# A change to a kernel

A Trainium2 kernel in raw Bass. Each change is traced through the code before it is run; then its result is given, and at the end why.

## The inputs

From the reference program:

~~~python
D_MODEL = 1024
BATCH = 1
SEQ = 256
DEPTH = 1
C_CONV = D_MODEL
K_CONV = 31
HEAD_DIM = 64
N_HEADS = D_MODEL // HEAD_DIM
N_KV_HEADS = N_HEADS // 8
GROUP = N_HEADS // N_KV_HEADS
WINDOW = 128
Q_BLOCK = 128
N_EXPERTS = 32
TOP_K = 4
D_FF = D_MODEL
SWIGLU_LIMIT = 7.0
SWIGLU_ALPHA = 1.702
MOE_BLOCK = 128
EPS = 1e-5
N_GLU = 2 * C_CONV
N_Q = N_HEADS * HEAD_DIM
N_KV = N_KV_HEADS * HEAD_DIM
N_GATE = 2 * D_MODEL
N_IN = N_GLU + N_Q + 2 * N_KV + N_GATE
kernel_name = "hybrid_conformer_swa_sink_alibi_moe"
_drawn_inputs = setup_inputs
def setup_inputs(seed: int = 0) -> dict:
    key = jax.random.key(seed)
    ks = jax.random.split(key, 26)
    f = jnp.float32
    nrm = lambda k, shape, s: jax.random.normal(k, shape, f) * s
    D, F, E = D_MODEL, D_FF, N_EXPERTS
    return {
        "x": nrm(ks[0], (BATCH, SEQ, D), 1.0),
        "g_mix": 1.0 + nrm(ks[1], (D,), 0.05),
        "w_in": nrm(ks[2], (D, N_IN), D ** -0.5),
        "b_in": nrm(ks[3], (N_IN,), 0.02),
        "conv_w": nrm(ks[4], (K_CONV, C_CONV), K_CONV ** -0.5),
        "conv_b": nrm(ks[5], (C_CONV,), 0.02),
        "conv_ln_g": 1.0 + nrm(ks[6], (C_CONV,), 0.05),
        "conv_ln_b": nrm(ks[7], (C_CONV,), 0.02),
        "w_conv_out": nrm(ks[8], (C_CONV, D), C_CONV ** -0.5),
        "b_conv_out": nrm(ks[9], (D,), 0.02),
        "attn_sinks": nrm(ks[10], (N_HEADS,), 0.5),
        "w_attn_out": nrm(ks[11], (N_Q, D), N_Q ** -0.5),
        "b_attn_out": nrm(ks[12], (D,), 0.02),
        "w_out": nrm(ks[13], (D, D), D ** -0.5),
        "g_ffn": 1.0 + nrm(ks[14], (D,), 0.05),
        "w_router": nrm(ks[15], (D, E), D ** -0.5),
        "b_router": nrm(ks[16], (E,), 0.01),
        "w_gate": nrm(ks[17], (E, D, F), D ** -0.5),
        "b_gate": nrm(ks[18], (E, F), 0.02),
        "w_up": nrm(ks[19], (E, D, F), D ** -0.5),
        "b_up": nrm(ks[20], (E, F), 0.02),
        "w_down": nrm(ks[21], (E, F, D), F ** -0.5),
        "b_down": nrm(ks[22], (E, D), 0.02),
        "g_final": 1.0 + nrm(ks[23], (D,), 0.05),
    }
def setup_inputs(seed=0):
    import zlib
    import numpy as np
    out = dict(_drawn_inputs(seed))
    spreads = {}
    factors = {'conv_ln_b': 3.074, 'b_gate': 6.501, 'b_up': 8.0, 'b_down': 6.139}
    for name, (base, spread) in spreads.items():
        noise = np.random.default_rng([zlib.crc32(name.encode()), seed]).standard_normal(out[name].shape)
        drawn = base * np.exp(spread * noise) if base else spread * noise
        out[name] = __import__('jax').numpy.asarray(drawn.astype(out[name].dtype))
    for name, factor in factors.items():
        out[name] = (out[name] * factor).astype(out[name].dtype)
    return out
~~~

## The kernel

This version passes the check below. Parts that the changes do not touch are left out, as marked.

~~~python
import concourse.bass as bass
from concourse import mybir
from contextlib import ExitStack
P = 128
D = 1024
T = 256
TT = T // P
C = D // P
KTAPS = 31
HD = 64
NH = 16
NE = 32
TOPK = 4
CAP = 64
EPS = 1e-5
LIMIT = 7.0
ALPHA = 1.702
SCALE = HD ** -0.5
SLOPES = [2.0 ** (-8.0 * (h + 1) / NH) for h in range(NH)]
NEG = -1e30
EXTRA = T * TOPK // CAP - 1
PASSES = T // CAP
NBLK = NE + EXTRA
SLOTS = 12
PIECE = 2048
COLS = PIECE // C
KPP = PIECE // D
N_GLU, N_Q, N_KV = 2 * D, D, 2 * 2 * HD
GLU_COLS = [off + COLS * i for i in range(D // COLS) for off in (0, D)]
IN_COLS = GLU_COLS + [N_GLU + COLS * i for i in range((N_Q + N_KV + 2 * D) // COLS)]
NZ = len(IN_COLS)
N_GLUP = len(GLU_COLS)
N_QP = N_Q // COLS
KV_PIECE = N_GLUP + N_QP
GATE0 = KV_PIECE + 1
NO = D // COLS
NW = D // (P * KPP)
# ... lines 38 to 40 left out
FRONT = WOUT0 + NW
MPE = 3 * NW
MORE = 8
MSLOTS = SLOTS + MORE
CYCLE = 5
assert CYCLE * MPE % MSLOTS == 0
VEC = {}
# ... lines 48 to 50 left out
    VEC[_name] = (_row, _n // P)
    _row += _n // P
VROWS = _row
def build(nc, t_in, out):
    f32, bf16, i32 = mybir.dt.float32, mybir.dt.bfloat16, mybir.dt.int32
    ALU = mybir.AluOpType
    ACT = mybir.ActivationFunctionType
    X = mybir.AxisListType.X
    ctx = ExitStack()
    with ctx:
        def sb(name, shape, dt=f32):
            return ctx.enter_context(nc.sbuf_tensor(name, shape, dt))
        def sem(name):
            return ctx.enter_context(nc.semaphore(name))
        ring = sb("ring", [P, SLOTS, PIECE])
        x = sb("x_tok", [P, TT, D])
        xh = sb("x_normed", [P, TT, D])
        hT = sb("hT", [P, C, T])
        u = sb("u_padded", [P, C, KTAPS - 1 + T])
        cv = sb("conv_out", [P, C, T])
        gates = sb("gates", [P, 2 * C, T])
        qT = sb("qT", [P, C, T])
        kpad = sb("kT_zero_padded", [P, 4, T])
        vT = sb("vT", [P, T])
        v = sb("v_tok", [P, TT, P])
        attn = sb("attention_work", [P, 9 * 4 * P])
        sc = attn[:, 0:6 * 4 * P].rearrange("p (b j s) -> p b j s", b=2, j=4)
        pt = attn[:, 6 * 4 * P:].rearrange("p (k s) -> p k s", k=3)
        vrows = attn[0:VROWS, 0:P]
        cw = attn[:, P:P + C * KTAPS].rearrange("p (c k) -> p c k", c=C)
        spare = sb("spare_piece", [P, PIECE])
        sigb = sb("glu_sigmoid", [P, 2, 2, T])
        vecs = sb("vectors", [P, VROWS])
        rows_d = sb("conv_w_rows_then_biases", [2 * NE, D])
        cwrows = rows_d[0:KTAPS, :]
        ident = sb("ident", [P, P])
        ident4 = sb("four_idents", [P, NE])
        ones = sb("ones", [P, P])
        ones_h = sb("ones_bf16", [P, P], bf16)
        before = sb("strictly_before", [P, P], bf16)
# ... lines 91 to 114 left out
        def over(t, off, *dims):
            flat = t[:].rearrange("p a b -> p (a b)") if len(t.shape) == 3 else t[:]
            n = 1
            for d in dims:
                n *= d
            ap = flat[:, off:off + n]
            if len(dims) == 2:
                ap = ap.rearrange("p (a b) -> p a b", a=dims[0])
            if len(dims) == 3:
                ap = ap.rearrange("p (a b c) -> p a b c", a=dims[0], b=dims[1])
            return ap
# ... lines 126 to 135 left out
        more = [spare[:], over(hT, 0, PIECE), over(u, 0, PIECE), attn[:, 0:PIECE], attn[:, PIECE:2 * PIECE],
                over(qT, 0, PIECE), over(gates, 0, PIECE), x[:].rearrange("p t d -> p (t d)")]
# ... lines 138 to 152 left out
        tab2 = over(gates, 1536, EXTRA, (PASSES - 1) * NE)
        rel = over(kpad, 0, PASSES - 1, NE)
        pos, blockno, eids, zero96, enum = (over(kpad, 96, 96), over(kpad, 192, EXTRA), over(kpad, 208, EXTRA),
                                            over(kpad, 224, 96), over(kpad, 320, NE))
        bank = [ctx.enter_context(nc.psum_tensor(f"bank{i}", [P, 512], f32)) for i in range(8)]
        Y = [[bank[2 * t + h] for h in range(2)] for t in range(TT)]
        A, B, G, DN = bank[4], bank[5], bank[6], bank[7]
        ROUTER_BANKS = ((0, 1), (2, 7))
        x_loaded = [sem(f"x_loaded{t}") for t in range(TT)]
        vecs_loaded, small_loaded, k_swapped = sem("vecs_loaded"), sem("small_loaded"), sem("k_swapped")
        bgu_loaded, bdown_loaded, gfin_loaded, out_stored = sem("bgu_loaded"), sem("bdown_loaded"), sem("gfin_loaded"), sem("out_stored")
        moe_full = [sem(f"moe_full{i}") for i in range(MSLOTS)]
        further_full = [sem(f"further_full{i}") for i in range(MPE)]
        slot_full = [sem(f"slot_full{i}") for i in range(SLOTS)]
        piece_done = sem("piece_done")
        consts = sem("consts")
        u_zero, u_ready = sem("u_zero"), sem("u_ready")
        squares, squares_dve, stds = sem("squares"), sem("squares_dve"), sem("stds")
        z_out, gates_on = sem("z_out"), sem("gates_on")
        ln_sq, ln_std, ln_sig = sem("ln_sq"), sem("ln_std"), sem("ln_sig")
        exps, pt_out, ot_out = sem("exps"), sem("pt_out"), sem("ot_out")
        vecsT, cwT, xTp = sem("vecsT"), sem("cwT"), sem("xTp")
        vtr, s_done, pt_done, pv_done, ln_mean, ln_var = (sem("vtr"), sem("s_done"), sem("pt_done"), sem("pv_done"),
                                                          sem("ln_mean"), sem("ln_var"))
        hfT_done, logit_done, rank_done = sem("hfT_done"), sem("logit_done"), sem("rank_done")
        dve = sem("dve_step")
        vecs_out, cw_out, xh_ready, hT_ready, v_out = sem("vecs_out"), sem("cw_out"), sem("xh_ready"), sem("hT_ready"), sem("v_out")
        taps = sem("taps")
        s_masked, p_ready = sem("s_masked"), sem("p_ready")
        ln_cen, ln_z, silu_ready, sums_ready = sem("ln_cen"), sem("ln_z"), sem("silu_ready"), sem("sums_ready")
        residual_done, k_zeroed = sem("residual_done"), sem("k_zeroed")
        mean_out, ident4_ready, parts_done, parts_out = sem("mean_out"), sem("ident4_ready"), sem("parts_done"), sem("parts_out")
        logits_out, x_added, bdown_used = sem("logits_out"), sem("x_added"), sem("bdown_used")
        y_out, mixed_ready, xnew_ready = sem("y_out"), sem("mixed_ready"), sem("xnew_ready")
        hfT_ready, le_ready, member_ready, weights_ready, wT_out = (sem("hfT_ready"), sem("le_ready"), sem("member_ready"),
                                                                sem("weights_ready"), sem("wT_out"))
        le_exp, rstd_ready, cnt_out = sem("le_exp"), sem("rstd_ready"), sem("cnt_out")
        n_ready, ov_ready, ov_step = sem("n_ready"), sem("ov_ready"), sem("ov_step")
        sel_ready, gathered, xg_out, xT_done, xT_ready = sem("sel_ready"), sem("gathered"), sem("xg_out"), sem("xT_done"), sem("xT_ready")
        selw_ready, swT_done, swT_out = sem("selw_ready"), sem("swT_done"), sem("swT_out")
        gmin_ready, sig_ready, act_steps, act_ready = sem("gmin_ready"), sem("sig_ready"), sem("act_steps"), sem("act_ready")
        actT_done, actT_out, yb_out = sem("actT_done"), sem("actT_out"), sem("yb_out")
        y_done, gain_on, ysum_ready, ysum_ready2 = sem("y_done"), sem("gain_on"), sem("ysum_ready"), sem("ysum_ready2")
        def vec(name, c, rows=slice(0, P)):
            return vecs[rows, VEC[name][0] + c:VEC[name][0] + c + 1]
        def by_cols(n):
            return ring[:, n % SLOTS, :].rearrange("p (c n) -> p c n", c=C)
        def by_rows(n):
            return ring[:, n % SLOTS, :].rearrange("p (k n) -> p k n", k=KPP)
        def arrived(eng, n, later=0):
            eng.wait_ge(slot_full[n % SLOTS], 16 * (n // SLOTS + 1) + 16 * later)
        def moe_slot(m):
            s = m % MSLOTS
            if s < SLOTS:
                return by_rows(FRONT + s)
            return more[s - SLOTS].rearrange("p (k n) -> p k n", k=KPP)
        def blocks(eng, run):
            for r in range(CYCLE):
                run(r, r, 0)
            with eng.Fori(1, NE // CYCLE) as cycle:
                for r in range(CYCLE):
                    run(cycle * CYCLE + r, r, cycle)
            for r in range(NE % CYCLE):
                run(NE // CYCLE * CYCLE + r, r, NE // CYCLE)
        block = ctx.enter_context(nc.Block())
        @block.sync
        def _(sp):
            for t in range(TT):
                sp.dma_start(x[:, t, :], t_in["x"][0, t * P:(t + 1) * P, :]).then_inc(x_loaded[t], 16)
            for name, (row, n) in VEC.items():
                sp.dma_start(vrows[row:row + n, :], t_in[name].rearrange("(c p) -> c p", p=P)).then_inc(vecs_loaded, 16)
            sp.dma_start(cwrows, t_in["conv_w"]).then_inc(vecs_loaded, 16)
            def fetch(n, dst, src):
                if n >= SLOTS:
                    sp.wait_ge(piece_done, n - SLOTS + 1)
                sp.dma_start(dst, src).then_inc(slot_full[n % SLOTS], 16)
            w_in = t_in["w_in"].rearrange("(c p) n -> p c n", p=P)
            for n, col in enumerate(IN_COLS):
                fetch(n, by_cols(n), w_in[:, :, col:col + COLS])
            for first, name in ((CONV0, "w_conv_out"), (ATTN0, "w_attn_out")):
                w = t_in[name].rearrange("(c p) n -> p c n", p=P)
                for i in range(NO):
                    fetch(first + i, by_cols(first + i), w[:, :, COLS * i:COLS * (i + 1)])
            w = t_in["w_out"].rearrange("(i k p) n -> i p k n", p=P, k=KPP)
            for i in range(NW):
                fetch(WOUT0 + i, by_rows(WOUT0 + i), w[i])
            def piece_of(e, j):
                w = t_in[("w_gate", "w_up", "w_down")[j // NW]].rearrange("e (i k p) n -> e i p k n", p=P, k=KPP)
                if isinstance(e, int):
                    return w[e, j % NW]
                return w[bass.ds(e, 1), j % NW].rearrange("a p k n -> p (a k) n")
            def load(m, e, j):
                sp.dma_start(moe_slot(m), piece_of(e, j)).then_inc(moe_full[m % MSLOTS], 16)
            def first_piece(m, free, value):
                sp.wait_ge(free, value)
                load(m, m // MPE, m % MPE)
            load(SLOTS, SLOTS // MPE, SLOTS % MPE)
# ... lines 250 to 259 left out
            first_piece(SLOTS + 6, piece_done, FRONT)
            sp.wait_ge(xh_ready, 2 * TT)
            first_piece(SLOTS + 7, x_added, 1)
            def expert_pieces(b, r, cycle):
                for j in range(MPE):
                    if isinstance(b, int) and b * MPE + j < MSLOTS:
                        continue
                    sp.wait_ge(piece_done, b * MPE + (FRONT + j - MSLOTS + 1))
                    load(r * MPE + j, b, j)
            blocks(sp, expert_pieces)
            sp.wait_ge(n_ready, 1)
            n_blocks = sp.value_load(nblk_i[0:1, 0:1], min_val=NE, max_val=NBLK)
            with sp.If(NE < n_blocks):
                sp.wait_ge(ov_ready, 1)
                sp.wait_ge(piece_done, FRONT + NE * MPE)
                with sp.Fori(NE, NBLK) as b:
                    with sp.If(b < n_blocks):
                        e = sp.value_load(eid_i[0:1, bass.ds(b - NE, 1)], min_val=0, max_val=NE - 1)
                        for j in range(MPE):
                            sp.wait_ge(piece_done, b * MPE + (FRONT + j - MPE + 1))
                            sp.dma_start(moe_slot(j), piece_of(e, j)).then_inc(further_full[j], 16)
            for t in range(TT):
                for h, half_ready in enumerate((ysum_ready, ysum_ready2)):
                    sp.wait_ge(half_ready, t + 1)
                    sp.dma_start(out[0, t * P:(t + 1) * P, h * 512:(h + 1) * 512],
                                 ysum[:, t, h * 512:(h + 1) * 512]).then_inc(out_stored, 16)
            sp.wait_ge(out_stored, 16 * 2 * TT)
        @block.gpsimd
        def _(pool):
            own = [0]
            def step(ins):
                own[0] += 1
                ins.then_inc(consts, 1)
                pool.wait_ge(consts, own[0])
            step(pool.memset(ident[:], 0.0))
            step(pool.affine_select(out=ident[:], in_=ident[:], compare_op=ALU.not_equal, fill=1.0, base=0,
                                    pattern=[[-1, P]], channel_multiplier=1))
            step(pool.memset(eps[:], EPS))
            assert own[0] == 3
            pool.memset(u[:, :, 0:KTAPS - 1], 0.0).then_inc(u_zero, 1)
            pool.memset(kpad[:], 0.0).then_inc(k_zeroed, 1)
            pool.dma_start(sinks[:], t_in["attn_sinks"].partition_broadcast(P)).then_inc(small_loaded, 16)
            pool.dma_start(brt[:], t_in["b_router"].partition_broadcast(P)).then_inc(small_loaded, 16)
            pool.dma_start(wrt[:], t_in["w_router"].rearrange("(c p) e -> p c e", p=P)).then_inc(small_loaded, 16)
            step(pool.memset(ones[:], 1.0))
            step(pool.memset(ones_h[:], 1.0))
            step(pool.memset(before[:], 1.0))
            step(pool.affine_select(out=before[:], in_=before[:], compare_op=ALU.is_gt, fill=0.0, base=0,
                                    pattern=[[1, P]], channel_multiplier=-1))
            step(pool.iota(ndist[:], pattern=[[1, 2 * P]], base=-P, channel_multiplier=-1,
                           allow_small_or_imprecise_dtypes=True))
            step(pool.affine_select(out=ndist[:], in_=ndist[:], compare_op=ALU.is_ge, fill=NEG, base=P,
                                    pattern=[[-1, 2 * P]], channel_multiplier=1))
            step(pool.affine_select(out=ndist[:], in_=ndist[:], compare_op=ALU.is_ge, fill=NEG, base=-1,
                                    pattern=[[1, 2 * P]], channel_multiplier=-1))
            step(pool.iota(iota[:], pattern=[[0, 2], [1, CAP]], base=1, channel_multiplier=0,
                           allow_small_or_imprecise_dtypes=True))
            for rows in (slice(0, NE), slice(NE, 2 * NE)):
                step(pool.iota(epart[rows, :], pattern=[[0, 1]], base=0, channel_multiplier=1,
                               allow_small_or_imprecise_dtypes=True))
            step(pool.memset(rank[:], 0.0))
            step(pool.memset(wts[:], 0.0))
            step(pool.memset(ehot[:], 0.0))
            for rows in (slice(0, NE), slice(NE, 2 * NE)):
                step(pool.affine_select(out=ehot[rows, 0:NE], in_=ehot[rows, 0:NE], compare_op=ALU.not_equal, fill=1.0,
                                        base=0, pattern=[[-1, NE]], channel_multiplier=1))
            pool.wait_ge(u_zero, 1)
            for i in range(N_GLUP // 2):
                pool.wait_ge(z_out, 2 * i + 2)
                pool.tensor_tensor(u[:, 2 * i:2 * i + 2, KTAPS - 1:], u[:, 2 * i:2 * i + 2, KTAPS - 1:],
                                   sigb[:, i % 2], ALU.mult).then_inc(u_ready, 1)
            pool.wait_ge(cwT, 1)
            pool.dma_start(bgate, t_in["b_gate"]).then_inc(bgu_loaded, 16)
            pool.dma_start(bup, t_in["b_up"]).then_inc(bgu_loaded, 16)
            pool.wait_ge(silu_ready, 1)
            pool.dma_start(bdown[0:NE, :], t_in["b_down"]).then_inc(bdown_loaded, 16)
            pool.wait_ge(bdown_used, 1)
            pool.dma_start(gfin, t_in["g_final"].partition_broadcast(P)).then_inc(gfin_loaded, 16)
        @block.scalar
        def _(act):
            act.wait_ge(consts, 3)
            act.preload_act_table(ACT.Sqrt)
            for t in range(TT):
                act.wait_ge(x_loaded[t], 16)
                act.activation(xh[:, t, :], x[:, t, :], ACT.Square, accum_out=ss[:, 0, t:t + 1]).then_inc(squares, 1)
                act.wait_ge(squares, t + 1)
                act.activation(std[:, 0, t:t + 1], ss[:, 0, t:t + 1], ACT.Sqrt, scale=1.0 / D, bias=eps[:, 0:1]).then_inc(stds, 1)
            act.wait_ge(vecs_out, 1)
            def evacuate(n, dst, func=ACT.Identity):
                act.wait_ge(piece_done, n + 1)
                for j in range(2):
                    last = act.activation(dst[j], bank[n % 3][:, j * T:(j + 1) * T], func,
                                          bias=vec("b_in", IN_COLS[n] // P + j))
                return last.then_inc(z_out, 1)
            for i in range(N_GLUP // 2):
                evacuate(2 * i, [u[:, 2 * i + j, KTAPS - 1:] for j in range(2)])
                if i >= 2:
                    act.wait_ge(u_ready, i - 1)
                act.wait_ge(piece_done, 2 * i + 2)
                for j in range(2):
                    last = act.activation(sigb[:, i % 2, j, :], bank[(2 * i + 1) % 3][:, j * T:(j + 1) * T], ACT.Sigmoid,
                                          bias=vec("b_in", IN_COLS[2 * i + 1] // P + j))
                last.then_inc(z_out, 1)
            for i in range(N_QP):
                evacuate(N_GLUP + i, [qT[:, 2 * i + j, :] for j in range(2)])
            act.wait_ge(k_zeroed, 1)
            act.wait_ge(piece_done, KV_PIECE + 1)
            for g in range(2):
                rows = slice(g * HD, (g + 1) * HD)
                act.activation(kpad[rows, 3 * g, :], bank[KV_PIECE % 3][rows, 0:T], ACT.Identity,
                               bias=vec("b_in", IN_COLS[KV_PIECE] // P, rows))
            act.activation(vT[:], bank[KV_PIECE % 3][:, T:2 * T], ACT.Identity,
                           bias=vec("b_in", IN_COLS[KV_PIECE] // P + 1)).then_inc(z_out, 1)
            act.wait_ge(z_out, KV_PIECE + 1)
            for g in range(2):
                act.dma_start(kpad[(1 - g) * HD:(2 - g) * HD, g + 1, :], kpad[g * HD:(g + 1) * HD, 3 * g, :]).then_inc(k_swapped, 16)
            def gate_piece(i):
                evacuate(GATE0 + i, [gates[:, 2 * i + j, :] for j in range(2)])
            def transposed_probs(q):
                if q >= 1:
                    act.wait_ge(pv_done, q)
                for k in range(3):
                    act.wait_ge(pt_done, 3 * q + k + 1)
                    act.activation(pt[:, k, :], bank[6 + k % 2][:], ACT.Copy).then_inc(pt_out, 1)
            def attention_out(q):
                act.wait_ge(pv_done, q + 1)
                for n in range(TT):
                    last = act.activation(oT[:, 2 * q:2 * q + 2, n * P:(n + 1) * P],
                                          bank[6 + n][:, 0:T].rearrange("p (c s) -> p c s", c=2), ACT.Copy)
                last.then_inc(ot_out, 1)
            def exponentials(q):
                act.wait_ge(s_masked, q + 1)
                for j in range(4):
                    for n, (lo, hi) in enumerate(((0, P), (P, 3 * P))):
                        act.activation(sc[:, q % 2, j, lo:hi], sc[:, q % 2, j, lo:hi], ACT.Exp, scale=SCALE,
                                       bias=sneg[:, q % 2, n, j:j + 1], accum_out=ssum[:, q % 2, n, j:j + 1])
                act.activation(ssnk[:, q % 2], ssnk[:, q % 2], ACT.Exp).then_inc(exps, 1)
# ... lines 397 to 410 left out
            act.wait_ge(ln_var, 1)
            act.activation(ln_stds, bank[3][:, 0:T], ACT.Sqrt, scale=1.0 / D, bias=eps[:, 0:1]).then_inc(ln_std, 1)
            attention_out(1)
            transposed_probs(2)
# ... lines 415 to 435 left out
            def copy_xg(k):
                act.wait_ge(gathered, k + 1)
                act.activation(xg, G[:], ACT.Copy).then_inc(xg_out, 1)
            def moe_block(b, then_gather=True):
                act.wait_ge(gmin_ready, b + 1)
                act.activation(sig, gmin, ACT.Sigmoid, scale=ALPHA).then_inc(sig_ready, 1)
                if then_gather:
                    act.wait_ge(act_steps, 2 * b + 1)
                    copy_xg(b + 1)
                act.wait_ge(actT_done, b + 1)
                act.activation(actT, A[:].rearrange("p (k h s) -> p k h s", k=4, h=2), ACT.Copy).then_inc(actT_out, 1)
                act.wait_ge(swT_done, b + 2)
                act.activation(swT, B[:, 0:T].rearrange("p (t s) -> p t s", t=TT), ACT.Copy).then_inc(swT_out, 1)
                act.wait_ge(piece_done, b * MPE + (FRONT + 3 * NW))
                act.activation(yb, DN[:], ACT.Copy).then_inc(yb_out, 1)
# ... lines 451 to 461 left out
            def half_scaled(t):
                act.wait_ge(rstd_ready, 2 + t)
                act.wait_ge(gain_on, 2 * t + 1)
                act.activation(ysum[:, t, 512:], ysum[:, t, 512:], ACT.Copy, scale=rstd[:, 0, t:t + 1]).then_inc(ysum_ready2, 1)
# ... lines 466 to 479 left out
        def _(dv):
            own = [0]
            def step(ins):
                own[0] += 1
                ins.then_inc(dve, 1)
                dv.wait_ge(dve, own[0])
            def normed_x(t):
                dv.wait_ge(stds, t + 1)
                step(dv.reciprocal(rstd[:, 0, t:t + 1], std[:, 0, t:t + 1]))
                dv.tensor_scalar(xh[:, t, :], x[:, t, :], rstd[:, 0, t:t + 1], None, ALU.mult).then_inc(xh_ready, 1)
            normed_x(0)
            normed_x(1)
# ... lines 492 to 495 left out
            for t in range(TT):
                for i in range(2):
                    dv.wait_ge(xTp, 2 * t + i + 1)
                    dv.tensor_tensor(hT[:, 4 * i:4 * i + 4, t * P:(t + 1) * P],
                                     bank[2 * t + i][:].rearrange("p (c s) -> p c s", c=4),
                                     vecs[:, g0 + 4 * i:g0 + 4 * i + 4].unsqueeze(2).to_broadcast([P, 4, P]),
                                     ALU.mult).then_inc(hT_ready, 1)
            dv.wait_ge(consts, 2)
            dv.reduce_sum(ident4[:], ident[:].rearrange("p (g e) -> p e g", e=NE), axis=X).then_inc(ident4_ready, 1)
            cb = VEC["conv_b"][0]
            dv.wait_ge(cwT, 1)
            dv.tensor_copy(cw, bank[7][:, 0:C * KTAPS].rearrange("p (c k) -> p c k", c=C)).then_inc(cw_out, 1)
            dv.wait_ge(small_loaded, 48)
            step(dv.tensor_scalar(sinks8[:], sinks[:], 1.0 / SCALE, None, ALU.mult))
            dv.wait_ge(cw_out, 1)
            with dv.Fori(0, C // 2) as i:
                dv.wait_ge(u_ready, i + 1)
                for k in range(KTAPS):
                    for j in range(2):
# ... lines 515 to 519 left out
                        else:
                            dv.wait_ge(taps, 2 * KTAPS * i + 2 * k + j - 1)
                            ins = dv.scalar_tensor_tensor(dst, src, w, dst, ALU.mult, ALU.add)
                        ins.then_inc(taps, 1)
            dv.wait_ge(taps, C * KTAPS)
            def mask_and_max(q):
                heads = slice(4 * q, 4 * q + 4)
                dv.wait_ge(s_done, q + 1)
                if q == 0:
                    dv.wait_ge(consts, 10)
                if q >= 2:
                    dv.wait_ge(pt_done, 3 * (q - 1))
                for j in range(4):
                    slope = SLOPES[4 * q + j] / SCALE
                    dv.scalar_tensor_tensor(sc[:, q % 2, j, 0:P], ndist[:, P:2 * P], slope,
                                            bank[3][:, j * P:(j + 1) * P], ALU.mult, ALU.add)
                    last = dv.scalar_tensor_tensor(sc[:, q % 2, j, P:3 * P], ndist[:], slope,
                                                   bank[4 + j // 2][:, (j % 2) * T:(j % 2 + 1) * T], ALU.mult, ALU.add)
                step(last)
                dv.reduce_max(smax[:, 0, :], sc[:, q % 2, :, 0:P], axis=X)
                step(dv.reduce_max(smax[:, 1, :], sc[:, q % 2, :, P:3 * P], axis=X))
                snk = sinks8[:, heads].unsqueeze(1).to_broadcast([P, 2, 4])
                step(dv.tensor_tensor(smax[:], smax[:], snk, ALU.max))
                step(dv.tensor_scalar(sneg[:, q % 2], smax[:], -SCALE, None, ALU.mult))
                snk = sinks[:, heads].unsqueeze(1).to_broadcast([P, 2, 4])
                dv.tensor_tensor(ssnk[:, q % 2], sneg[:, q % 2], snk, ALU.add).then_inc(s_masked, 1)
            def divide(q):
                dv.wait_ge(exps, q + 1)
                step(dv.tensor_tensor(ssum[:, q % 2], ssum[:, q % 2], ssnk[:, q % 2], ALU.add))
                step(dv.reciprocal(ssum[:, q % 2], ssum[:, q % 2]))
                for n, (lo, hi) in enumerate(((0, P), (P, 3 * P))):
                    last = dv.tensor_tensor(sc[:, q % 2, :, lo:hi], sc[:, q % 2, :, lo:hi],
                                            ssum[:, q % 2, n, :].unsqueeze(2).to_broadcast([P, 4, hi - lo]), ALU.mult)
                last.then_inc(p_ready, 1)
            def out_piece(k, i):
                n = (CONV0, ATTN0)[k] + i
                dv.wait_ge(piece_done, n + 1)
                dv.wait_ge(gates_on, 1)
                for j in range(2):
                    c = 2 * i + j
                    last = dv.scalar_tensor_tensor(gates[:, k * C + c, :], bank[n % 3][:, j * T:(j + 1) * T],
                                                   vec(("b_conv_out", "b_attn_out")[k], c), gates[:, k * C + c, :],
                                                   ALU.add, ALU.mult)
                last.then_inc(y_out, 1)
            def further_blocks():
                NP = PASSES - 1
                own = [0]
                def step(ins):
                    own[0] += 1
                    ins.then_inc(ov_step, 1)
                    dv.wait_ge(ov_step, own[0])
# ... lines 571 to 581 left out
                step(dv.tensor_tensor(tab, tab, ff.unsqueeze(1).to_broadcast([P, EXTRA, NP * NE]), ALU.mult))
                def picked(dst, values):
                    step(dv.tensor_tensor(tab2, tab, values.unsqueeze(1).to_broadcast([P, EXTRA, NP * NE]), ALU.mult))
                    step(dv.reduce_sum(dst, tab2, axis=X))
# ... lines 586 to 606 left out
            dv.wait_ge(ln_mean, 1)
            dv.tensor_scalar(ln_means, bank[3][:, 0:T], 1.0 / D, None, ALU.mult).then_inc(mean_out, 1)
            dv.wait_ge(mean_out, 1)
            dv.tensor_tensor(cen[:], cv[:], ln_means.unsqueeze(1).to_broadcast([P, C, T]), ALU.subtract).then_inc(ln_cen, 1)
            mask_and_max(1)
# ... lines 612 to 615 left out
            divide(2)
            dv.wait_ge(ln_std, 1)
            step(dv.reciprocal(ln_rstds, ln_stds))
            step(dv.tensor_tensor(cen[:], cen[:], ln_rstds.unsqueeze(1).to_broadcast([P, C, T]), ALU.mult))
# ... lines 620 to 622 left out
            dv.wait_ge(ln_sig, 1)
            dv.tensor_tensor(cen[:], cen[:], sq, ALU.mult).then_inc(silu_ready, 1)
            mask_and_max(3)
            out_piece(0, 0)
# ... lines 627 to 629 left out
            for i in range(NO):
                out_piece(1, i)
                dv.wait_ge(y_out, NO + i + 1)
                dv.tensor_tensor(gates[:, 2 * i:2 * i + 2, :], gates[:, 2 * i:2 * i + 2, :],
                                 gates[:, C + 2 * i:C + 2 * i + 2, :], ALU.add).then_inc(mixed_ready, 1)
            g1 = VEC["g_ffn"][0]
            for t in range(TT):
                for h in range(2):
                    if t == 0 or h == 0:
                        dv.wait_ge(residual_done, t + 1)
                    else:
                        dv.wait_ge(piece_done, FRONT)
# ... lines 642 to 644 left out
                for i in range(2):
                    dv.wait_ge(hfT_done, 2 * t + i + 1)
                    dv.tensor_tensor(hfT[:, 4 * i:4 * i + 4, t * P:(t + 1) * P],
                                     bank[ROUTER_BANKS[t][i]][:].rearrange("p (c s) -> p c s", c=4),
                                     vecs[:, g1 + 4 * i:g1 + 4 * i + 4].unsqueeze(2).to_broadcast([P, 4, P]),
                                     ALU.mult).then_inc(hfT_ready, 1)
                dv.wait_ge(parts_done, t + 1)
                dv.tensor_copy(logit_parts[:, t, :], bank[3][:, t * P:(t + 1) * P]).then_inc(parts_out, 1)
# ... lines 653 to 674 left out
            dv.tensor_copy(member_h[:], member).then_inc(member_ready, 1)
            dv.wait_ge(consts, 18)
            dv.wait_ge(rank_done, 1)
            step(dv.scalar_tensor_tensor(rank[:, :, 0:NE], bank[4][:, 0:TT * NE].rearrange("p (t e) -> p t e", t=TT), 1.0,
                                         member, ALU.add, ALU.mult))
            def select(b):
                if not isinstance(b, int) or b > 0:
                    dv.wait_ge(gathered, b)
                for t in range(TT):
                    last = dv.tensor_scalar(sel[:, t, :], iota[:, 0, :], rank[:, t, bass.ds(b, 1)], None, ALU.is_equal)
                last.then_inc(sel_ready, 1)
            def tokensT(b):
                dv.wait_ge(xT_done, b + 1)
                dv.tensor_scalar(bsel[0:2 * NE, :], ones[0:2 * NE, 0:CAP], ehot[:, bass.ds(b, 1)], None, ALU.mult)
                ge = vecs[:, g1:g1 + C].rearrange("p (h k) -> p k h", h=2).unsqueeze(3).to_broadcast([P, 4, 2, CAP])
                dv.tensor_tensor(xT, G[:].rearrange("p (k h s) -> p k h s", k=4, h=2), ge, ALU.mult).then_inc(xT_ready, 1)
            def moe_block(b, then_gather=True):
                if then_gather:
                    select(b + 1)
# ... lines 694 to 700 left out
                dv.wait_ge(sig_ready, b + 1)
                dv.tensor_tensor(gmin, gmin, sig, ALU.mult).then_inc(act_steps, 1)
                dv.wait_ge(piece_done, b * MPE + (FRONT + 2 * NW))
                dv.tensor_scalar(uclip, B[:], LIMIT, -LIMIT, ALU.min, ALU.max).then_inc(act_steps, 1)
                dv.wait_ge(act_steps, 2 * b + 2)
                dv.scalar_tensor_tensor(hidden, uclip, 1.0, gmin, ALU.add, ALU.mult).then_inc(act_ready, 1)
                if then_gather:
                    tokensT(b + 1)
# ... lines 709 to 714 left out
            dv.tensor_tensor(wts[:, :, 0:NE], le, quota[:, 2, :].unsqueeze(2).to_broadcast([P, TT, NE]),
                             ALU.mult).then_inc(weights_ready, 1)
            dv.wait_ge(cnt_out, 1)
            for k in range(1, PASSES):
                last = dv.tensor_scalar(flag[:, k - 1, :], cnt, float(CAP * k), None, ALU.is_gt)
            step(last)
            step(dv.reduce_sum(nblk_f[:, 0:1], flag.rearrange("p a b -> p (a b)"), axis=X))
            dv.tensor_scalar(nblk_i[:], nblk_f[:, 0:1], float(NE), None, ALU.add).then_inc(n_ready, 1)
            tokensT(0)
            dv.wait_ge(swT_done, 1)
# ... lines 725 to 737 left out
            for t in range(TT):
                dv.wait_ge(y_done, t + 1)
                for h in (1, 0):
                    if h == 0:
                        dv.wait_ge(squares, 2 * TT + 2 * t + 1)
                    cols = slice(h * 512, (h + 1) * 512)
                    dv.tensor_tensor(ysum[:, t, cols], Y[t][h][:], gfin[:, cols], ALU.mult).then_inc(gain_on, 1)
                dv.wait_ge(squares, 2 * TT + 2 * t + 2)
                dv.tensor_tensor(ss[:, 2, t:t + 1], ss[:, 2, t:t + 1], ss[:, 3, t:t + 1], ALU.add).then_inc(squares_dve, 1)
                dv.wait_ge(stds, TT + 2 + t)
                dv.reciprocal(rstd[:, 0, t:t + 1], std[:, 0, t:t + 1]).then_inc(rstd_ready, 1)
                dv.wait_ge(rstd_ready, 2 + t)
                dv.wait_ge(gain_on, 2 * t + 2)
                dv.tensor_scalar(ysum[:, t, 0:512], ysum[:, t, 0:512], rstd[:, 0, t:t + 1], None, ALU.mult).then_inc(ysum_ready, 1)
        @block.tensor
        def _(pe):
            pe.wait_ge(consts, 2)
            def to_columns(src, t, banks, ready, done):
                pe.wait_ge(ready, t + 1)
                for i in range(2):
                    for j in range(4):
                        c = 4 * i + j
                        last = pe.transpose(bank[banks[i]][:, j * P:(j + 1) * P], src[:, t, c * P:(c + 1) * P], ident[:])
                    last.then_inc(done, 1)
            to_columns(xh, 0, (0, 1), xh_ready, xTp)
            pe.wait_ge(vecs_loaded, 16 * (len(VEC) + 1))
            pe.transpose(bank[6][:, 0:VROWS], vrows, ident[0:VROWS, 0:VROWS]).then_inc(vecsT, 1)
            to_columns(xh, 1, (2, 3), xh_ready, xTp)
            for c in range(C):
                last = pe.transpose(bank[7][:, c * KTAPS:(c + 1) * KTAPS], cwrows[:, c * P:(c + 1) * P],
                                    ident[0:KTAPS, 0:KTAPS])
            last.then_inc(cwT, 1)
            pe.wait_ge(hT_ready, 4)
            def project(n, src):
                arrived(pe, n)
                if n >= 3:
                    m = n - 3
                    if m < NZ:
                        pe.wait_ge(z_out, m + 1)
                    else:
                        pe.wait_ge(y_out, m - NZ + 1)
                w = by_cols(n)
                for j in range(2):
                    for c in range(C):
                        last = pe.matmul(bank[n % 3][:, j * T:(j + 1) * T], w[:, c, j * P:(j + 1) * P], src[:, c, :],
                                         start=(c == 0), stop=(c == C - 1))
                last.then_inc(piece_done, 1)
            def scores(q):
                if q == 0:
                    pe.wait_ge(k_swapped, 32)
                else:
                    pe.wait_ge(s_masked, q)
                for n in (1, 0):
                    keys = slice(0, (n + 1) * P)
                    if n == 0 and q == 1:
                        pe.wait_ge(mean_out, 1)
                    if n == 0 and q == 3:
                        pe.wait_ge(ln_std, 1)
                    for j in range(2):
                        dst = bank[3][:, j * T:(j + 1) * T] if n == 0 else bank[4 + j][:]
                        last = pe.matmul(dst, qT[:, 2 * q + j, n * P:(n + 1) * P],
                                         kpad[:, q // 2 * 2:q // 2 * 2 + 2, keys], start=True, stop=True)
                last.then_inc(s_done, 1)
            def turn_probs(q):
                pe.wait_ge(p_ready, q + 1)
                if q >= 1:
                    pe.wait_ge(ot_out, q)
                for k in range(3):
                    if k == 2:
                        pe.wait_ge(pt_out, 3 * q + 1)
                    for j in range(4):
                        last = pe.transpose(bank[6 + k % 2][:, j * P:(j + 1) * P],
                                            sc[:, q % 2, j, k * P:(k + 1) * P], ident[:])
                    last.then_inc(pt_done, 1)
            def attend(q):
                pe.wait_ge(pt_out, 3 * q + 3)
                kv = slice(q // 2 * HD, (q // 2 + 1) * HD)
                for dst, keys, k, start, stop in ((6, 0, 0, True, True), (7, 0, 1, True, False), (7, 1, 2, False, True)):
                    for par in range(2):
                        probs = pt[:, k, :].rearrange("p (c two s) -> p c two s", c=2, two=2)[:, :, par, :]
                        last = pe.matmul(bank[dst][par * HD:(par + 1) * HD, 0:T], v[:, keys, kv], probs,
                                         start=start, stop=stop)
                last.then_inc(pv_done, 1)
            def sum_over_partitions(k, masked, done):
                pe.wait_ge(sums_ready, k + 1)
                pe.wait_ge(s_masked, masked)
                pe.matmul(bank[3][:, 0:T], ones[:], ln_sums, start=True, stop=True).then_inc(done, 1)
            for n in range(GATE0 + 1):
                project(n, hT)
            pe.wait_ge(z_out, GATE0)
            pe.wait_ge(vecs_out, 1)
            for t in range(TT):
                last = pe.transpose(bank[6][:, t * P:(t + 1) * P], vT[:, t * P:(t + 1) * P], ident[:])
            last.then_inc(vtr, 1)
            scores(0)
            for i in range(1, 5):
                project(GATE0 + i, hT)
            sum_over_partitions(0, 1, ln_mean)
            scores(1)
            pe.wait_ge(cw_out, 1)
            pe.wait_ge(v_out, 1)
            turn_probs(0)
            project(GATE0 + 5, hT)
            attend(0)
            scores(2)
# ... lines 843 to 860 left out
            def residual(t, i):
                arrived(pe, WOUT0 + i)
                pe.wait_ge(mixed_ready, i + 1)
                for h in range(2):
                    for k in range(KPP):
                        last = pe.matmul(bank[3 + 2 * t + h][:], gates[:, 2 * i + k, t * P:(t + 1) * P],
                                         by_rows(WOUT0 + i)[:, k, h * 512:(h + 1) * 512],
                                         start=(i == 0 and k == 0), stop=(i == NW - 1 and k == KPP - 1))
                    if t == 1 and h == 0 and i == NW - 1:
                        last.then_inc(residual_done, 1)
                return last
            def router_logits(t):
                pe.wait_ge(hfT_ready, 2 * t + 2)
                for c in range(C):
                    rows = slice(c % 4 * NE, (c % 4 + 1) * NE)
                    last = pe.matmul(bank[3][rows, t * P:(t + 1) * P], wrt[:, c, :], hfT[:, c, t * P:(t + 1) * P],
                                     start=(c < 4), stop=(c >= 4))
                last.then_inc(parts_done, 1)
            def sum_of_parts(t):
                pe.wait_ge(parts_out, t + 1)
                pe.wait_ge(ident4_ready, 1)
                pe.matmul(bank[3][:, T + t * NE:T + (t + 1) * NE], logit_parts[:, t, :], ident4[:],
                          start=True, stop=True).then_inc(logit_done, 1)
            def add_x(t, h):
                return pe.matmul(Y[t][h][:], ident[:], x[:, t, h * 512:(h + 1) * 512], start=True, stop=False)
            for i in range(NW):
                last = residual(0, i)
            last.then_inc(residual_done, 1)
            for i in range(NW):
                last = residual(1, i)
# ... lines 891 to 907 left out
            pe.matmul(bank[4][:, 2 * NE:3 * NE], ones_h[:], member_h[:, 0, :], start=True, stop=False)
            pe.matmul(bank[4][:, 2 * NE:3 * NE], ones_h[:], member_h[:, 1, :], start=False, stop=True).then_inc(rank_done, 1)
            def gather(k):
                pe.wait_ge(sel_ready, k + 1)
                for t in range(TT):
                    for h in range(2):
                        last = pe.matmul(G[h * CAP:(h + 1) * CAP, :], sel[:, t, :], xh[:, t, h * 512:(h + 1) * 512],
                                         start=(t == 0), stop=(t == TT - 1))
                last.then_inc(gathered, 1)
            def tokensT(k):
                pe.wait_ge(xg_out, k + 1)
                for i in range(4):
                    last = pe.transpose(G[:, i * P:(i + 1) * P], xg[:, i * P:(i + 1) * P], ident[:])
                last.then_inc(xT_done, 1)
            def scatter(ends=False):
                for t in range(TT):
                    for h in range(2):
                        rows = slice(h * CAP, (h + 1) * CAP)
                        last = pe.matmul(Y[t][h][:], swT[rows, t, :], yb[rows, :], start=False, stop=ends)
                    if ends:
                        last.then_inc(y_done, 1)
            def product(dst, first, piece, lhs, bias):
                for i in range(NW):
                    j = first + i
# ... lines 932 to 942 left out
            def start_y():
                pe.wait_ge(wT_out, 1)
                pe.wait_ge(bdown_loaded, 16)
                for t in range(TT):
                    for h in range(2):
                        last = pe.matmul(Y[t][h][:], wT[:, t * P:(t + 1) * P], bdown[0:NE, h * 512:(h + 1) * 512],
                                         start=False, stop=False)
                last.then_inc(bdown_used, 1)
            def piece_of_cycle(r, cycle):
                def piece(j):
                    m = r * MPE + j
                    pe.wait_ge(moe_full[m % MSLOTS], cycle * (16 * CYCLE * MPE // MSLOTS) + 16 * (m // MSLOTS + 1))
                    return moe_slot(m)
                return piece
            def piece_of_further(i):
                def piece(j):
                    pe.wait_ge(further_full[j], i * 16 + 16)
                    return moe_slot(j)
                return piece
# ... lines 962 to 1010 left out
_ORDER = ["x", "g_mix", "w_in", "b_in", "conv_w", "conv_b", "conv_ln_g", "conv_ln_b", "w_conv_out", "b_conv_out",
          "attn_sinks", "w_attn_out", "b_attn_out", "w_out", "g_ffn", "w_router", "b_router", "w_gate", "b_gate",
          "w_up", "b_up", "w_down", "b_down", "g_final"]
def kernel(**inputs):
# ... lines 1015 to 1019 left out
    for name in _ORDER:
        a = np.ascontiguousarray(inputs[name])
        arrays[f"in_{name}"] = a
        aps[name] = nc.dram_tensor(f"in_{name}", a.shape, mybir.dt.from_np(a.dtype), kind="ExternalInput").ap()
    out = nc.dram_tensor("out_y", (1, T, D), mybir.dt.float32, kind="ExternalOutput").ap()
# ... lines 1025 to 1028 left out
~~~

## The check

Each version is built for the chip and then run in the instruction-level simulator with its race detector on. The run must end, and the outputs must be finite and agree with the reference within bounds. A version can fail by a data race, a semaphore race, a deadlock, NaN or inf, wrong values, a read of memory that it has not written, or a refusal by the build. The simulator fills memory that was never written with NaN and refuses most reads of bytes that still belong to an earlier tile.

## Change 1, to the kernel above

~~~diff
--- before.py
+++ after.py
@@ -70,7 +70,7 @@
         cv = sb("conv_out", [P, C, T])
         gates = sb("gates", [P, 2 * C, T])
         qT = sb("qT", [P, C, T])
-        kpad = sb("kT_zero_padded", [P, 4, T])
+        kpad = sb("kT_twice", [P, 4, T])
         vT = sb("vT", [P, T])
         v = sb("v_tok", [P, TT, P])
         attn = sb("attention_work", [P, 9 * 4 * P])
@@ -165,7 +165,7 @@
         further_full = [sem(f"further_full{i}") for i in range(MPE)]
         slot_full = [sem(f"slot_full{i}") for i in range(SLOTS)]
         piece_done = sem("piece_done")
-        consts = sem("consts")
+        consts, cw_loaded, s_upper = sem("consts"), sem("cw_loaded"), sem("s_upper")
         u_zero, u_ready = sem("u_zero"), sem("u_ready")
         squares, squares_dve, stds = sem("squares"), sem("squares_dve"), sem("stds")
         z_out, gates_on = sem("z_out"), sem("gates_on")
@@ -180,7 +180,7 @@
         taps = sem("taps")
         s_masked, p_ready = sem("s_masked"), sem("p_ready")
         ln_cen, ln_z, silu_ready, sums_ready = sem("ln_cen"), sem("ln_z"), sem("silu_ready"), sem("sums_ready")
-        residual_done, k_zeroed = sem("residual_done"), sem("k_zeroed")
+        residual_done = sem("residual_done")
         mean_out, ident4_ready, parts_done, parts_out = sem("mean_out"), sem("ident4_ready"), sem("parts_done"), sem("parts_out")
         logits_out, x_added, bdown_used = sem("logits_out"), sem("x_added"), sem("bdown_used")
         y_out, mixed_ready, xnew_ready = sem("y_out"), sem("mixed_ready"), sem("xnew_ready")
@@ -219,9 +219,6 @@
         def _(sp):
             for t in range(TT):
                 sp.dma_start(x[:, t, :], t_in["x"][0, t * P:(t + 1) * P, :]).then_inc(x_loaded[t], 16)
-            for name, (row, n) in VEC.items():
-                sp.dma_start(vrows[row:row + n, :], t_in[name].rearrange("(c p) -> c p", p=P)).then_inc(vecs_loaded, 16)
-            sp.dma_start(cwrows, t_in["conv_w"]).then_inc(vecs_loaded, 16)
             def fetch(n, dst, src):
                 if n >= SLOTS:
                     sp.wait_ge(piece_done, n - SLOTS + 1)
@@ -297,7 +294,6 @@
             step(pool.memset(eps[:], EPS))
             assert own[0] == 3
             pool.memset(u[:, :, 0:KTAPS - 1], 0.0).then_inc(u_zero, 1)
-            pool.memset(kpad[:], 0.0).then_inc(k_zeroed, 1)
             pool.dma_start(sinks[:], t_in["attn_sinks"].partition_broadcast(P)).then_inc(small_loaded, 16)
             pool.dma_start(brt[:], t_in["b_router"].partition_broadcast(P)).then_inc(small_loaded, 16)
             pool.dma_start(wrt[:], t_in["w_router"].rearrange("(c p) e -> p c e", p=P)).then_inc(small_loaded, 16)
@@ -337,6 +333,10 @@
             pool.dma_start(gfin, t_in["g_final"].partition_broadcast(P)).then_inc(gfin_loaded, 16)
         @block.scalar
         def _(act):
+            for name, (row, n) in VEC.items():
+                act.dma_start(vrows[row:row + n, :], t_in[name].rearrange("(c p) -> c p", p=P)).then_inc(vecs_loaded, 16)
+            for lo, hi in ((0, 16), (16, KTAPS)):
+                act.dma_start(cwrows[lo:hi, :], t_in["conv_w"][lo:hi, :]).then_inc(cw_loaded, 16)
             act.wait_ge(consts, 3)
             act.preload_act_table(ACT.Sqrt)
             for t in range(TT):
@@ -362,17 +362,16 @@
                 last.then_inc(z_out, 1)
             for i in range(N_QP):
                 evacuate(N_GLUP + i, [qT[:, 2 * i + j, :] for j in range(2)])
-            act.wait_ge(k_zeroed, 1)
             act.wait_ge(piece_done, KV_PIECE + 1)
             for g in range(2):
                 rows = slice(g * HD, (g + 1) * HD)
-                act.activation(kpad[rows, 3 * g, :], bank[KV_PIECE % 3][rows, 0:T], ACT.Identity,
+                act.activation(kpad[rows, g, :], bank[KV_PIECE % 3][rows, 0:T], ACT.Identity,
                                bias=vec("b_in", IN_COLS[KV_PIECE] // P, rows))
             act.activation(vT[:], bank[KV_PIECE % 3][:, T:2 * T], ACT.Identity,
                            bias=vec("b_in", IN_COLS[KV_PIECE] // P + 1)).then_inc(z_out, 1)
             act.wait_ge(z_out, KV_PIECE + 1)
             for g in range(2):
-                act.dma_start(kpad[(1 - g) * HD:(2 - g) * HD, g + 1, :], kpad[g * HD:(g + 1) * HD, 3 * g, :]).then_inc(k_swapped, 16)
+                act.dma_start(kpad[(1 - g) * HD:(2 - g) * HD, g, :], kpad[g * HD:(g + 1) * HD, g, :]).then_inc(k_swapped, 16)
             def gate_piece(i):
                 evacuate(GATE0 + i, [gates[:, 2 * i + j, :] for j in range(2)])
             def transposed_probs(q):
@@ -534,7 +533,7 @@
                     dv.scalar_tensor_tensor(sc[:, q % 2, j, 0:P], ndist[:, P:2 * P], slope,
                                             bank[3][:, j * P:(j + 1) * P], ALU.mult, ALU.add)
                     last = dv.scalar_tensor_tensor(sc[:, q % 2, j, P:3 * P], ndist[:], slope,
-                                                   bank[4 + j // 2][:, (j % 2) * T:(j % 2 + 1) * T], ALU.mult, ALU.add)
+                                                   bank[4 + j % 2][:, (j // 2) * T:(j // 2 + 1) * T], ALU.mult, ALU.add)
                 step(last)
                 dv.reduce_max(smax[:, 0, :], sc[:, q % 2, :, 0:P], axis=X)
                 step(dv.reduce_max(smax[:, 1, :], sc[:, q % 2, :, P:3 * P], axis=X))
@@ -760,13 +759,9 @@
                         last = pe.transpose(bank[banks[i]][:, j * P:(j + 1) * P], src[:, t, c * P:(c + 1) * P], ident[:])
                     last.then_inc(done, 1)
             to_columns(xh, 0, (0, 1), xh_ready, xTp)
-            pe.wait_ge(vecs_loaded, 16 * (len(VEC) + 1))
+            pe.wait_ge(vecs_loaded, 16 * len(VEC))
             pe.transpose(bank[6][:, 0:VROWS], vrows, ident[0:VROWS, 0:VROWS]).then_inc(vecsT, 1)
             to_columns(xh, 1, (2, 3), xh_ready, xTp)
-            for c in range(C):
-                last = pe.transpose(bank[7][:, c * KTAPS:(c + 1) * KTAPS], cwrows[:, c * P:(c + 1) * P],
-                                    ident[0:KTAPS, 0:KTAPS])
-            last.then_inc(cwT, 1)
             pe.wait_ge(hT_ready, 4)
             def project(n, src):
                 arrived(pe, n)
@@ -787,16 +782,19 @@
                     pe.wait_ge(k_swapped, 32)
                 else:
                     pe.wait_ge(s_masked, q)
-                for n in (1, 0):
-                    keys = slice(0, (n + 1) * P)
-                    if n == 0 and q == 1:
-                        pe.wait_ge(mean_out, 1)
-                    if n == 0 and q == 3:
-                        pe.wait_ge(ln_std, 1)
-                    for j in range(2):
-                        dst = bank[3][:, j * T:(j + 1) * T] if n == 0 else bank[4 + j][:]
-                        last = pe.matmul(dst, qT[:, 2 * q + j, n * P:(n + 1) * P],
-                                         kpad[:, q // 2 * 2:q // 2 * 2 + 2, keys], start=True, stop=True)
+                if q == 1:
+                    pe.wait_ge(mean_out, 1)
+                if q == 3:
+                    pe.wait_ge(ln_std, 1)
+                for r, n, j in ((0, 1, 0), (1, 0, 0), (1, 0, 1), (0, 1, 1), (1, 1, 0), (0, 0, 0), (1, 1, 1), (0, 0, 1)):
+                    rows = slice(r * HD, (r + 1) * HD)
+                    if (r, n, j) == (0, 0, 0):
+                        pe.wait_ge(s_upper, q + 1)
+                    dst = bank[4 + r][:, j * T:(j + 1) * T] if n == 1 else bank[3][:, (2 * j + r) * P:(2 * j + r + 1) * P]
+                    last = pe.matmul(dst, qT[rows, 2 * q + j, n * P:(n + 1) * P], kpad[rows, q // 2, 0:(n + 1) * P],
+                                     start=True, stop=True)
+                    if (r, n, j) == (1, 0, 1):
+                        last.then_inc(s_upper, 1)
                 last.then_inc(s_done, 1)
             def turn_probs(q):
                 pe.wait_ge(p_ready, q + 1)
@@ -822,7 +820,15 @@
                 pe.wait_ge(sums_ready, k + 1)
                 pe.wait_ge(s_masked, masked)
                 pe.matmul(bank[3][:, 0:T], ones[:], ln_sums, start=True, stop=True).then_inc(done, 1)
-            for n in range(GATE0 + 1):
+            def conv_taps():
+                pe.wait_ge(cw_loaded, 32)
+                for c in range(C):
+                    last = pe.transpose(bank[7][:, c * KTAPS:(c + 1) * KTAPS], cwrows[:, c * P:(c + 1) * P],
+                                        ident[0:KTAPS, 0:KTAPS])
+                last.then_inc(cwT, 1)
+            project(0, hT)
+            conv_taps()
+            for n in range(1, GATE0 + 1):
                 project(n, hT)
             pe.wait_ge(z_out, GATE0)
             pe.wait_ge(vecs_out, 1)
~~~

### Trace

1. The hunks in order.
 - `kpad` is renamed `kT_twice`, with the same shape [P, 4, T].
 - Semaphores `cw_loaded` and `s_upper` are added and `k_zeroed` is removed.
 - SP loses the `vrows` loads and the single `cwrows` load.
 - Pool loses the memset of `kpad`.
 - ACT gains the `vrows` loads (on `vecs_loaded`) and two `cwrows` loads, rows 0:16 and 16:31 (on `cw_loaded`).
 - ACT loses the `k_zeroed` wait, writes K to `kpad[rows, g, :]`, and its two copies go to the other half of the same index g.
 - DVE reads `bank[4 + j % 2]` at column `(j // 2) * T`.
 - PE waits `16 * len(VEC)` and loses the inline `cwT` transposes.
 - `scores` becomes eight matmuls with K = 64 on banks 3, 4 and 5, with `s_upper` and with the `mean_out` and `ln_std` waits moved up.
 - `conv_taps` runs after `project(0, hT)`.

2. Vector loads. Each entry of `VEC` gives one `act.dma_start(vrows[row:row + n, :], ...)` adding 16, and PE waits `16 * len(VEC)`, which is the full total, so no partial count can meet it. The former `+ 1` was the `cwrows` load, now on its own semaphore. ACT is an HWDGE issuer, so plain copies from it are legal. The DMAs precede `act.wait_ge(consts, 3)`, and nothing earlier writes `attn`, where `vrows` lives. This closes.

3. `cwrows`. Two DMAs cover rows 0–15 and 16–30, which is all 31 taps. `pe.wait_ge(cw_loaded, 32)` takes both in full. Its later overwriter is `pool.dma_start(bgate, ...)`, held by `pool.wait_ge(cwT, 1)`; `cwT` is still on the last transpose, and matmuls complete in program order.

4. Does moving `cwT` after `project(0)` close a cycle? `project(0)` needs `slot_full[0]` and `hT_ready` 4. DVE raises the four `hT_ready` before it reaches `dv.wait_ge(cwT, 1)`; those need `xTp`, which PE issued before. Pool reaches its `cwT` wait only after the GLU loop, whose `z_out` value goes to 8. Those evacuations need `piece_done` from projects 0 to 7 and `u_ready` from Pool, neither of which needs `cwT`. ACT waits `vecs_out`, from the transpose into bank 6 that still precedes. Project 3 waits `z_out` 1, which ACT gives from piece 0. There is no cycle.

5. Bank 7 under `conv_taps`: the transposes write columns 0 to 247. DVE copies them out after `cwT`, and the next writer of bank 7 is `turn_probs(0)`, after `pe.wait_ge(cw_out, 1)`. The neighbours on PE are projects 0 and 1, on banks 0 and 1. The banks are disjoint.

6. Who writes `kpad` now? ACT writes g=0: rows 0:64 of index 0; g=1: rows 64:128 of index 1. After `act.wait_ge(z_out, KV_PIECE + 1)` the DMAs write rows 64:128 of index 0 from rows 0:64, and rows 0:64 of index 1 from rows 64:128. Sources and destinations of the two copies are disjoint. Indices 0 and 1 are thus full on 128 partitions; indices 2 and 3 are unwritten, and `scores` reads only `kpad[rows, q // 2, ...]`, with q // 2 equal to 0 or 1.

7. Could a later alias depend on the removed zeros? The printed ones are `rel`, `pos`, `blockno`, `eids`, `zero96` and `enum`, ending at column 352, below 512. `zero96` spans columns 224 to 319, which already held K in rows 0:64 of index 0 before the change, so the memset could not have served as its zeros. Part of `further_blocks` is left out, so its own writes are not visible; the old contents rule out dependence for that name. The removed `k_zeroed` wait ordered ACT after that memset; with the memset gone nothing needs it. The `u` padding is still ordered by `u_zero` and `u_ready`.

8. K arrival: `scores(0)` waits `k_swapped` 32, two DMAs of 16, issued after ACT had waited for the `z_out` of its `vT` write, which follows its own K writes. PE also passed `pe.wait_ge(z_out, GATE0)`, and GATE0 equals KV_PIECE + 1. `qT` was evacuated before that.

9. Head arithmetic. Chunk 2q + j holds head 2j + r of the group of four in rows r*64. For n = 1 the destination is `bank[4 + r][:, j*T:(j+1)*T]`. DVE's head index J = 2j + r reads `bank[4 + J % 2]` at `(J // 2) * T`: J=0 bank 4 col 0, J=1 bank 5 col 0, J=2 bank 4 col 256, J=3 bank 5 col 256. They match. For n = 0, `(2 * j + r) * P` equals J*P, which DVE reads in bank 3. Key head: q = 0, 1 use index 0 and q = 2, 3 use index 1, as GROUP = 8 demands. Dropping the zero rows leaves the product unchanged.

10. Operands: both start at partition 0 or 64 with 64 rows, legal row-tile starts, and the output has 128 partitions and at most 256 fp32 columns in one bank. Each is one complete group with `start=True, stop=True`. A start clears bits, not data, so earlier columns of the bank survive.

11. Do two row tiles write one bank at once? The Trainium skill's PSUM page warns that different row tiles may not access one bank together and that software must order them. Run of q = 0:
 - (0,1,0) bank 4, tile 0.
 - (1,0,0) bank 3, tile 64.
 - (1,0,1) bank 3, tile 64, raises `s_upper` to 1.
 - (0,1,1) bank 4, tile 0.
 - (1,1,0) bank 5, tile 64.
 - (0,0,0) after `pe.wait_ge(s_upper, 1)`, bank 3, tile 0.
 - (1,1,1) bank 5, tile 64.
 - (0,0,1) bank 3, tile 0.
 Bank 4 sees only tile 0 and bank 5 only tile 64; bank 3 changes tile once, behind the wait. (1,0,0) finishes before (1,0,1), since the same skill's TensorE page gives matmuls completing in program order. For q = 3 the wait is 4 and the increments total 4.

12. Across calls: at q = 1 the first bank 3 write is tile 64, after tile 0 of q = 0 and the full-row `sum_over_partitions(0, ...)`. That sum waits `s_masked` 1, and `mean_out` 1 proves it finished and was read. At q = 2 `s_masked` 2 follows `s_done` 2. At q = 3, `ln_std` shows ACT is done with bank 3. Banks 4 and 5 follow `s_masked` as well.

13. Does `s_done` on (0,0,1), tile 0, vouch for (1,1,1) in the other tile? The TensorE page says a single increment on the last tile's matmul is sound, because completion follows program order even when tiles overlap. DVE therefore reads banks 3, 4 and 5 after all eight.

14. Earlier waits as a deadlock? `mean_out` comes from DVE after `ln_mean`, whose matmul PE issues before `scores(1)`; DVE issues it before `mask_and_max(1)`. `ln_std` needs `ln_var`. The PE lines between `scores(2)` and `residual` are left out, but the old `scores(3)` held the same wait before its `s_done`, and its earlier matmuls raised no semaphore, so nothing could have depended on them. `s_upper` needs only matmuls already issued. No new cycle follows.

15. Weighing: no fault is found. The riskiest access is bank 3 written by both row tiles within one `scores` call, closed by `pe.wait_ge(s_upper, q + 1)`; the next is the unzeroed `kpad`, closed by the two copies and `pe.wait_ge(k_swapped, 32)`. The forecast is that the version passes.

Verdict before the run: it passes the check (chance of passing: 88 in 100).

### Result

The version passed the check. It also gave the right result on a Trainium2 chip.

## Why change 1 passed

A near version failed with a data race:

~~~text
PsumBankConflict: PSUM bank conflict (core 0): PE WRITE(bank3) and the earlier PE WRITE(bank3) both use PSUM bank 3, partitions 0-31, and nothing orders them: the earlier instruction is PE instruction #254 and engine PE is only synchronized with PE instructions through #233. PSUM collision: two Tensor Engine matmuls from different row tiles (stationary operands at SBUF partitions 64 and 0, tiling mode 64x128) write the same PSUM bank quadrant (partitions 0-127 and 0-127) without ordering. The PE array runs different row tiles of one tiling mode concurrently; on trn2 this is NRT error 1004 (PSUM_COLLISION) at 4 or more fp32 columns per matmul and silently wrong sums at 1-2 columns.
[cut]
~~~

From that version to this one:

~~~diff
--- before.py
+++ after.py
@@ -166,5 +166,5 @@
         slot_full = [sem(f"slot_full{i}") for i in range(SLOTS)]
         piece_done = sem("piece_done")
-        consts, cw_loaded = sem("consts"), sem("cw_loaded")
+        consts, cw_loaded, s_upper = sem("consts"), sem("cw_loaded"), sem("s_upper")
         u_zero, u_ready = sem("u_zero"), sem("u_ready")
         squares, squares_dve, stds = sem("squares"), sem("squares_dve"), sem("stds")
@@ -789,7 +789,11 @@
                 for r, n, j in ((0, 1, 0), (1, 0, 0), (1, 0, 1), (0, 1, 1), (1, 1, 0), (0, 0, 0), (1, 1, 1), (0, 0, 1)):
                     rows = slice(r * HD, (r + 1) * HD)
+                    if (r, n, j) == (0, 0, 0):
+                        pe.wait_ge(s_upper, q + 1)
                     dst = bank[4 + r][:, j * T:(j + 1) * T] if n == 1 else bank[3][:, (2 * j + r) * P:(2 * j + r + 1) * P]
                     last = pe.matmul(dst, qT[rows, 2 * q + j, n * P:(n + 1) * P], kpad[rows, q // 2, 0:(n + 1) * P],
                                      start=True, stop=True)
+                    if (r, n, j) == (1, 0, 1):
+                        last.then_inc(s_upper, 1)
                 last.then_inc(s_done, 1)
             def turn_probs(q):
~~~

The place most easily broken is bank 3 inside one `scores(q)` call. Its n = 0 products go there from both row tiles: (1,0,0) and (1,0,1) with operands at partition 64, then (0,0,0) and (0,0,1) with operands at partition 0. The PSUM skill page states the rule and the message repeats it: different row tiles may not write one bank at the same time, and software must order them.

`pe.wait_ge(s_upper, q + 1)` stands before (0,0,0), and `last.then_inc(s_upper, 1)` is attached to (1,0,1), so both upper-tile writes to bank 3 have finished when the lower tile starts on that bank. Four calls give increments 1 to 4 against waits of 1 to 4. Banks 4 and 5 need no such wait inside a call, because `bank[4 + r]` gives each tile its own bank.

The near version lacks only the `s_upper` declaration, wait and increment. It stopped on two PE writes to bank 3, "stationary operands at SBUF partitions 64 and 0". The message prints ids and no loop triple. The later write is likely (0,0,0), and the earlier one, #254, is likely (1,0,0) or (1,0,1). The old full-height matmuls used all 128 rows, so they had no separate row tiles.

This version's right result on the chip is a run of its own.

The trace in hindsight. The forecast was right. Step 11 decided it: it listed all eight matmuls by bank and row tile and found bank 3 the only shared one, behind the wait. Step 12 carried this across calls.

Step 7 has a false detail: columns "224 to 319, which already held K in rows 0:64 of index 0". Index 0 ends at column 255; columns 256 to 319 lie in index 1, where the old copy put K in rows 64:128. Its conclusion stands, since either part already held K.

Step 3 takes `bgate` as the overwriter of `cwrows`, though its definition is left out. Step 7 leans on unseen parts of `further_blocks`, and step 14 on unseen PE lines. The pass settles these doubts for the tested inputs.

To carry over. When full-height matmuls are split into 64-row tiles, list for each PSUM bank quadrant which row tile writes it in issue order, and check that a wait or an explicit drain that covers the earlier write stands at every change between row tiles of one tiling mode there.
